# A change to a kernel

A Trainium2 kernel in Tile for eight cores. Each change is traced through the code before it is run; then its result is given, and at the end why.

## The inputs

From the reference program:

~~~python
D_MODEL = 1024
BATCH = 1
SEQ = 512
DEPTH = 1
GRID_W = 64
CTX_LEN = 256
RET_HEADS = 4
RET_QK_DIM = 256
RET_V_DIM = 512
RET_CHUNK = 128
CONV_DIM = D_MODEL
CONV_WIDTH = 31
D_FF = 2816
ROPE_BASE = 10000.0
EPS = 1e-6
N_MOD = 9
RET_QK_W = RET_HEADS * RET_QK_DIM
RET_V_W = RET_HEADS * RET_V_DIM
K0 = RET_QK_W
V0 = 2 * RET_QK_W
G0 = V0 + RET_V_W
C0 = G0 + RET_V_W
GA0 = C0 + 2 * CONV_DIM
GB0 = GA0 + D_MODEL
IN_WIDTH = GB0 + D_MODEL
IN_SPLITS = (K0, V0, G0, C0, GA0, GB0)
kernel_name = 'hybrid_retention_conformer_dit'
F32 = jnp.float32
_first_inputs = setup_float32
_narrow_inputs = setup_float32
~~~

The reference program's inputs, by name, type and shape, before any split over the cores:

~~~text
x: bfloat16 [1, 512, 1024]
c: bfloat16 [1, 1024]
ctx: bfloat16 [1, 256, 1024]
c_ctx: bfloat16 [1024]
w_mod: bfloat16 [1, 1024, 9216]
b_mod: bfloat16 [1, 9216]
norm_ffn1: bfloat16 [1, 1024]
w_ffn1_in: bfloat16 [1, 1024, 5632]
w_ffn1_out: bfloat16 [1, 2816, 1024]
norm_mix: bfloat16 [1, 1024]
w_in: bfloat16 [1, 1024, 10240]
ret_decay_f: bfloat16 [1, 4]
ret_decay_b: bfloat16 [1, 4]
ret_gn_w: bfloat16 [1, 2048]
w_ret_out: bfloat16 [1, 2048, 1024]
conv_w: bfloat16 [1, 31, 1024]
conv_b: bfloat16 [1, 1024]
conv_ln_w: bfloat16 [1, 1024]
conv_ln_b: bfloat16 [1, 1024]
w_conv_out: bfloat16 [1, 1024, 1024]
w_out: bfloat16 [1, 1024, 1024]
norm_ffn2: bfloat16 [1, 1024]
w_ffn2_in: bfloat16 [1, 1024, 5632]
w_ffn2_out: bfloat16 [1, 2816, 1024]
final_norm: bfloat16 [1024]
~~~

## The kernel

This version passes the check below. Parts that the changes do not touch are left out, as marked.

~~~python
import numpy as np
from concourse import mybir
import concourse.bass as bass
BF = mybir.dt.bfloat16
F32 = mybir.dt.float32
ACT = mybir.ActivationFunctionType
OP = mybir.AluOpType
AX = mybir.AxisListType
EPS = 1e-6
G8 = [list(range(8))]
SZ = (128, 128, 96)
LNEXP = "natural_log_exp_and_others"
SILU = "silu_and_others"
CC, CA, CB = 0, 1, 2
# ... lines 15 to 21 stand in the diff
        "w_ret_out": (None, None, e), "w_conv_out": (None, None, e),
    }
def kernel(tc, ins, outs):
    nc = tc.nc
    out = outs[0]
    ds = bass.ds
    import ml_dtypes
    bf = ml_dtypes.bfloat16
    inv = 10000.0 ** (-np.arange(0, 128, 2, dtype=np.float64) / 128.0)
    p64 = np.arange(128) % 64
    sgn = np.where(np.arange(128) < 64, -1.0, 1.0)[:, None]
    ar = np.arange(8)[None, :] * inv[p64][:, None]
# ... lines 34 to 46 stand in the diff
        hh = r // 2
        sel[r, 2 * hh: 2 * hh + 2, :] = 1.0 / 512
    sel_d = nc.inline_tensor(sel.astype(bf), name="sel_tab")
    import contextlib
    st = contextlib.ExitStack()
    with st:
        wp = st.enter_context(tc.sbuf_pool(name="w", bufs=1))
# ... lines 54 to 58 left out
            def tile(self, shape, dt, name, bufs=None, tag=None):
                if shape[-1] <= 32 and len(shape) == 2:
                    return tp_.tile(shape, dt, name=name, tag="tt", bufs=4)
                return tp_.tile(shape, dt, name=name, tag="h%d" % (2 if dt == BF else 4), bufs=3)
        tp = TP()
        bank = [0]
        def psum_at(i):
            return pp.tile([128, 512], F32, name="ps", tag="b%d" % i, bufs=1)
        def psum():
            bank[0] += 1
            return psum_at(bank[0] % 8)
        def psum_bf():
            bank[0] += 1
            return pp.tile([128, 1024], BF, name="psb", tag="b%d" % (bank[0] % 8), bufs=1)
        U1 = ap.tile([128, 3, 8, 8, 32], BF, name="U1")
        RX1 = ap.tile([128, 3, 8, 256], BF, name="RX1")
        U2 = ap.tile([128, 3, 8, 8, 32], BF, name="U2")
        WM = ap.tile([128, 8192], BF, name="WM")
        SM = ap.tile([128, 6144], BF, name="SM")
        wm0 = ap.tile([128, 2048], BF, name="wm0")
        MG0 = ap.tile([128, 8, 32], F32, name="MG0")
# ... lines 80 to 92 left out
        wm1 = WM[:, 0:7168]
# ... lines 94 to 96 left out
        SG = view(U1, 4096, 2048)[0:8].rearrange("p (a f) -> p a f", a=4)
        SL = view(RX1, 2048, 2048)[0:8].rearrange("p (a f) -> p a f", a=4)
        RXw = [RX1[:, 0], RX1[:, 2]]
        U3 = U2[:, 0:2]
        FO = view(WM, 0, 8192)[0:64].rearrange("p (r d) -> p r d", r=8)
        xc = view(SM, 0, 1024)[0:32]
        xab = view(SM, 1024, 1024)[0:64]
        xn = view(SM, 4352, 1536, True).rearrange("p (c k i) -> p c k i", c=3, k=8)
        m1 = view(SM, 5888, 224, True).rearrange("p (a b) -> p a b", b=2)
        P = view(SM, 0, 3072).rearrange("p (k f) -> p k f", k=6)
        oT = view(SM, 3072, 1024).rearrange("p (j f) -> p j f", j=2)
        rgs = view(SM, 4096, 1024).rearrange("p (j f) -> p j f", j=2)
# ... lines 109 to 122 stand in the diff
        bm = ins["b_mod"][0, :]
        rows0 = wp.tile([24, 128], BF, name="rows0")
        rows1 = wp.tile([108, 128], BF, name="rows1")
        nc.gpsimd.dma_start(out=rows0[0:16, :], in_=r128(bm[0:2048]))
        nc.gpsimd.dma_start(out=rows0[16:24, :], in_=r128(ins["norm_ffn1"][0, :]))
        dec = wp.tile([128, 2, 4], BF, name="dec")
        nc.gpsimd.dma_start(out=dec[:, 0, :], in_=ins["ret_decay_f"][0:1, :].to_broadcast([128, 4]))
        nc.gpsimd.dma_start(out=dec[:, 1, :], in_=ins["ret_decay_b"][0:1, :].to_broadcast([128, 4]))
        pid = nc.partition_id()
        hd = pid // 2
        bulk = []
        def big(eng, out_, in_, depth=2):
            i = eng.dma_start(out=out_, in_=in_)
            if len(bulk) >= depth:
# ... lines 137 to 150 stand in the diff
            big(nc.sync, w[:, 0:2, :], ins[nm][0, 0:256, :].rearrange("(t p) d -> p t d", p=128))
            nc.sync.dma_start(out=w[0:96, 2, :], in_=ins[nm][0, 256:352, :])
            return w
        w1i = load_in("w_ffn1_in")
        cc_ctx = tc.collective(replica_groups=G8, sems=31, shared_outs=[MG0[:], MG1[:], U1[:], RX1[:], U2[:], WM[:], wk[:], wv[:]])
        cc = cc_ctx.__enter__()
        semi = [0]
        def bcast(dst, src, pat, **kw):
            s = cc.sems[semi[0]]
            semi[0] += 1
            cc.remote_dma_broadcast_einops(dst, src, remote_sem=s, **{("rearrange" if "S" in pat.split("->")[0] else "repeat"): pat}, **kw)
            cc.wait_inc(s, 16, acquire=[dst])
        AG = "R p f -> S p R f"
# ... lines 164 to 167 left out
        def load_win(nm, off, n, w=None):
# ... lines 169 to 173 left out
        wq = load_win("wq", hd * 256, 256)
        wca = load_win("wca", pid * 128 + 6144, 128)
        wcg = load_win("wcg", pid * 128 + 7168, 128)
        wrg = load_win("wrg", pid * 256 + 4096, 256)
        wga = load_win("wga", pid * 128 + 8192, 128)
        wgb = load_win("wgb", pid * 128 + 9216, 128)
        epsb = wp.tile([128, 1], F32, name="epsb")
        nc.vector.memset(epsb[:], EPS)
        lnq = wp.tile([128, 1], F32, name="lnq")
        nc.vector.memset(lnq[:], float(np.log(1.0 / 16)))
# ... lines 184 to 187 left out
        cf = wp.tile([128, 2], F32, name="cf")
        nc.scalar.activation(cf[:], ccol[:], ACT.Silu)
        nc.scalar.preload_act_table_set(LNEXP)
# ... lines 191 to 210 stand in the diff
        def flat(a):
            return a.rearrange("p k i -> p (k i)")
        px2 = psum_bf()
        for k in range(8):
# ... lines 215 to 223 stand in the diff
            return sq
        def stat_mm(sq):
            p = psum()
            for k in range(8):
                nc.tensor.matmul(p[:, 0:32], onesm[:], sq[:, k * 32:(k + 1) * 32], start=(k == 0), stop=(k == 7))
            return p
        def rstd(p):
            rb = tp.tile([128, 32], F32, name="rb")
# ... lines 232 to 237 stand in the diff
            x_, y_, w_ = w[:, 0], w[:, 1], w[:, 2]
            nc.vector.tensor_scalar(x_, src, scale, EPS, op0=OP.mult, op1=OP.add)
            nc.vector.tensor_scalar(y_.bitcast(I32), x_.bitcast(I32), 1, None, op0=OP.logical_shift_right)
            nc.vector.tensor_scalar(y_.bitcast(I32), y_.bitcast(I32), -1.0, float(0x5f3759df), op0=OP.mult, op1=OP.add)
            for _ in range(2):
                nc.vector.tensor_mul(w_, y_, y_)
# ... lines 244 to 259 stand in the diff
                nc.tensor.matmul(pw[:], ident, wm0[:, 0:512], start=True, stop=True)
        warm(8)
        MS = wp.tile([128, 32], F32, name="MS")
# ... lines 263 to 280 stand in the diff
        dflat = dsel[:].rearrange("p a b -> p (a b)")
        dabs = wp.tile([128, 2], F32, name="dabs")
        lgn = wp.tile([128, 2], F32, name="lgn")
        b1 = wp.tile([128, 2], F32, name="b1")
        nc.scalar.activation(dabs[:], dflat, ACT.Abs)
        nc.scalar.activation(dabs[:], dabs[:], ACT.Exp, scale=-1.0)
        nc.scalar.activation(dabs[:], dabs[:], ACT.Ln, bias=1.0)
        nc.vector.scalar_tensor_tensor(lg[:], dflat, 0.0, dabs[:], op0=OP.min, op1=OP.subtract)
# ... lines 289 to 303 left out
        addrow("lw", r128(ins["conv_ln_w"][0, :]), 1)
        addrow("lb", r128(ins["conv_ln_b"][0, :]), 1)
        addrow("gn", r128(ins["ret_gn_w"][0, :]), 2)
        rope_t = wp.tile([128, 144], F32, name="rope_t")
        nc.gpsimd.dma_start(out=rope_t[:], in_=rope_d[:])
        selg = wp.tile([8, 128], BF, name="selg")
        nc.gpsimd.dma_start(out=selg[:], in_=sel_d[ds(pid, 1)].rearrange("r a b -> (r a) b"))
# ... lines 311 to 317 stand in the diff
                self.kind = "ps" if kind == "ps" else SHAPE[kind][0]
        KIND = {"ps": 8, "k1": 11, "k05": 10, "k4": 2, "k2": 4, "rb": 4, "hid": 3}
        SHAPE = {"f": ("k1", [128, 256], F32), "b": ("k05", [128, 256], BF), "pb": ("k4", [128, 2048], BF), "uc": ("k4", [128, 2048], BF), "cvb": ("k4", [128, 2048], BF),
                 "on": ("k2", [128, 512], F32), "ob": ("k1", [128, 512], BF), "stt": ("k2", [1, 4, 256], BF), "rb": ("rb", [128, 32], F32),
# ... lines 322 to 327 left out
        def T(eng, dur, fn, r=(), w=(), tab=None, out=0.0, rel=0.0):
# ... lines 329 to 350 left out
        def send(dst, src, pat, r, w, nbytes, strict=None):
# ... lines 352 to 355 left out
        def simulate(boosts):
# ... lines 357 to 380 left out
            TK = 3.413
# ... lines 382 to 391 left out
            while ready:
# ... lines 393 to 431 left out
                st_, t = pick
                pre = None
                if e == "act" and t.tab and t.tab != table:
                    pre = table = t.tab
                for b in t.bufs:
                    if b not in bslot:
                        _, q = slot_time(b.kind)
                        bslot[b] = q
# ... lines 440 to 446 stand in the diff
                en = st_ + dur
                for b in t.bufs:
                    nuse[b] -= 1
                    bend[b] = max(bend.get(b, 0.0), en)
                res[t.idx] = (st_, en, pre)
# ... lines 452 to 467 left out
        def late(load):
            i_ = load()
            if last_pe[0] is not None:
                tc.add_manual_dep(i_.ins, last_pe[0].ins.name, mybir.DependencyInfo(mybir.DependencyClass.Sync, mybir.DependencyReason.DATA), reason="after the exchanges")
        def run():
# ... lines 473 to 477 left out
            for t in order:
                assert all(d.idx in done for d in t.deps)
                done.add(t.idx)
                for b in t.bufs:
                    if b.t is None:
# ... lines 483 to 485 left out
                        else:
                            _, sh, dt = SHAPE[b.name]
# ... lines 488 to 491 left out
        def mm(n, cols=256):
            return n * cols * 0.000512 + 0.02
        ROWB = 128 * 512 * 8
        def ffn_in(U, ukey, wi, wkey, hid, tiles=False):
            for t in range(3):
                sz = SZ[t]
                ps = Buf("ps")
                for m in range(2):
# ... lines 500 to 506 stand in the diff
                    hb = hid.t
                    if tiles:
                        v3 = "p (r j q) -> p r j q"
                        nc.vector.tensor_mul(hb[:sz, t, :].rearrange("p (j r q) -> p r j q", j=2, r=8), ps.t[:sz, 256:512].rearrange(v3, r=8, j=2), sa.t[:sz].rearrange(v3, r=8, j=2))
                    else:
                        nc.vector.tensor_mul(hb[:sz, t, :], ps.t[:sz, 256:512], sa.t[:sz])
                T("dve", 0.34, g, r=[ps, sa], w=[(hid, t)])
# ... lines 514 to 518 left out
        def ffn_out(hid, RX, rxkey):
            pb = Buf("pb")
            for i in range(4):
                ps = Buf("ps")
                def f(i=i, ps=ps):
                    for d in range(2):
                        for t in range(3):
                            MM(ps.t[:, d * 256:(d + 1) * 256], w1o[:SZ[t], t, (2 * i + d) * 128:(2 * i + d + 1) * 128], hid.t[:SZ[t], t, :], start=(t == 0), stop=(t == 2))
                T("pe", mm(6), f, r=[(hid, t) for t in range(3)] + ["wo1"], w=[ps])
                def g(i=i, ps=ps):
                    src = ps.t[:].rearrange("p (k s i) -> p k s i", k=2, s=8)
                    dst = pbv(pb).rearrange("p s k i -> p k s i")[:, 2 * i:2 * i + 2]
                    if i % 2 == 0:
                        nc.scalar.copy(dst, src)
                    else:
                        nc.vector.tensor_copy(dst, src)
# ... lines 535 to 538 left out
            def f():
                for k in range(8):
                    MM(ps.t[:, 0:32], onesm[:], sq.t[:, k * 32:(k + 1) * 32], start=(k == 0), stop=(k == 7))
# ... lines 542 to 546 left out
        def rstd_n(ps):
            rb, res_ = Buf("rb"), {}
            def f():
                res_["v"] = rstd_v(ps.t[:, 0:32], 32)
# ... lines 551 to 554 left out
        def finish_norm(t_, rb, rbv, sh, dst, dkey, extra=(), also=()):
            T("dve", 0.34, lambda: nc.vector.tensor_mul(k3(t_), k3(t_), rbv()), r=[rb, t_], w=[t_])
            ub = Buf("b")
            T("dve", 0.34, lambda: nc.vector.tensor_add(k3(ub), k3(t_), bk(sh())), r=[t_] + list(extra), w=[ub])
            send(dst.rearrange("p r k i -> p r (k i)"), lambda: ub.t[:], AG, r=[ub], w=[dkey] + list(also), nbytes=ROWB)
        def chain1(c):
            v = 1 if c == CC else 0
            ps = Buf("ps")
            def f():
                for r in range(8):
                    MM(ps.t[:, 0:256], ident, RX1[:, c, r, :], start=(r == 0), stop=(r == 7))
            T("pe", mm(8), f, r=[("RX1", c)], w=[ps])
            rs_ = Buf("f")
            T("dve", 0.34, lambda: nc.vector.tensor_mul(k3(rs_), ps.t[:, 0:256].rearrange("p (k i) -> p k i", k=8), bk(G1h[:, v, :])), r=[ps, "mods"], w=[rs_])
            T("dve", 0.34, lambda: nc.vector.tensor_add(hc(c), hc(c), k3(rs_)), r=[rs_], w=[("h", c)])
            sq = Buf("b")
            T("act", 0.31, lambda: nc.scalar.activation(sq.t[:], flat(hc(c)), ACT.Square), r=[("h", c)], w=[sq])
            pst = stat(sq)
            t_ = Buf("f")
# ... lines 574 to 593 stand in the diff
                    nc.vector.tensor_scalar(col[:, 0:56], col[:, 0:56], 0.125, None, op0=OP.mult)
                    for o in (16, 40):
                        nc.vector.tensor_scalar(col[:, o:o + 8], col[:, o:o + 8], 0.125, None, op0=OP.add)
# ... lines 597 to 619 left out
                        nc.vector.tensor_mul(A2[:, v, :], MY[:, 16:24, v], C("nm", 0, 8))
# ... lines 621 to 626 left out
        w2 = {}
# ... lines 628 to 642 left out
        for h_ in range(2):
            load(lambda h_=h_: late(lambda: big(nc.sync, wro[:, h_ * 8:h_ * 8 + 8, :], ins["w_ret_out"][0, h_ * 1024:(h_ + 1) * 1024].rearrange("(k p) f -> p k f", p=128))), ["wro%d" % h_], 1.46, REL[0] + h_ * 1.5)
        load(lambda: late(lambda: big(nc.sync, wco[:], ins["w_conv_out"][0].rearrange("(k p) f -> p k f", p=128))), ["wco"], 1.46, REL[1])
        load(lambda: late(lambda: big(nc.sync, wo[:], ins["w_out"][0])), ["wo"], 0.75, REL[2])
# ... lines 647 to 661 stand in the diff
            def f(a=a):
                o, n = (0, 16) if a == 0 else (16, 15)
                nc.vector.tensor_mul(cdiag[:, o:o + n, :], E32.unsqueeze(1).to_broadcast([128, n, 32]), C("cw", o, n).unsqueeze(2).to_broadcast([128, n, 32]))
# ... lines 665 to 672 left out
        for hf in range(2):
            ps = Buf("ps")
            def f(hf=hf, ps=ps):
                for k in range(4):
                    for a in range(2):
                        MM(ps.t[:, k * 128:(k + 1) * 128], g2[:, a, hf * 4 + k:hf * 4 + k + 1].to_broadcast([128, 128]), ident, start=(a == 0), stop=(a == 1))
# ... lines 679 to 682 left out
                def f(t=t, hf=hf):
                    w_ = w2["o"][:SZ[t], t, hf * 512:(hf + 1) * 512]
                    nc.gpsimd.tensor_mul(w_, w_, G3B[:SZ[t], hf * 512:(hf + 1) * 512])
# ... lines 686 to 690 left out
        yp = ap.tile([128, 544], BF, name="yp")
# ... lines 692 to 698 left out
        def c0_(c):
            return (c - 1) * 256
        def proj(w, j, c, ps=None, o=0, wkey=None):
            ps = ps or Buf("ps")
            def f():
                for k in range(8):
                    MM(ps.t[:, o:o + 256], w[:, k, j * 128:(j + 1) * 128], U2[:, c, :, k, :], start=(k == 0), stop=(k == 7))
            T("pe", mm(8), f, r=[("U2", c)] + ([wkey] if wkey else []), w=[ps])
            return ps
        def rope(w, d, dkey, j, c, wkey):
# ... lines 709 to 722 stand in the diff
            T("act", 0.54, f, r=[ps], w=[sw])
            T("dve", 0.34, lambda: nc.vector.tensor_mul(v3(ta.t[:]), v3(ps.t[:, 0:256]), bc(cos)), r=[ps], w=[ta])
            T("pool", 0.68, lambda: nc.gpsimd.tensor_mul(v3(sw.t[:]), v3(sw.t[:]), bc(sin)), r=[sw], w=[sw])
            T("dve", 0.34, lambda: nc.vector.tensor_add(d[:, j, c0:c0 + 256], ta.t[:], sw.t[:]), r=[ta, sw], w=[(dkey, c, j)])
# ... lines 727 to 731 left out
                def f(j=j, ps=ps):
                    u_ = uc.t[:].rearrange("p (k f) -> p k f", k=8)
                    for k in range(8):
                        MM(ps.t[:, 0:256], u_[:, k, j * 128:(j + 1) * 128], wv[:, k, :], start=(k == 0), stop=(k == 7))
# ... lines 736 to 738 left out
        def sigm(dst, src, r, w, use):
            b = Buf("f")
            T("act", 0.27, lambda: nc.scalar.activation(b.t[:], src(), ACT.Tanh, scale=0.5), r=r, w=[b], tab="S")
            T("dve", 0.2, lambda: nc.vector.tensor_scalar(dst(b), b.t[:], 0.5, 0.5, op0=OP.mult, op1=OP.add), r=[b], w=w)
            return b
        def cv(c):
            ps = Buf("ps")
            proj(wca, 0, c, ps, 0, "wca")
            proj(wcg, 0, c, ps, 256, "wcg")
# ... lines 748 to 754 stand in the diff
                ps = proj(wrg, j, c, wkey="wrg")
                b = Buf("f")
                T("act", 0.27, lambda ps=ps, b=b: nc.scalar.activation(b.t[:], ps.t[:, 0:256], ACT.Silu), r=[ps], w=[b], tab="S")
                T("dve", 0.27, lambda j=j, b=b: nc.vector.tensor_scalar(rgs[:, j, c0:c0 + 256], b.t[:], C("gn", j), None, op0=OP.mult), r=[b], w=[("rgs", c, j)])
        def gate(w, dst, key, c):
            key_w = "w" + key
            ps = proj(w, 0, c, wkey=key_w)
            c0 = c0_(c)
# ... lines 763 to 765 left out
        for c in (CA, CB):
            for j in range(2):
                rope(wk, kT, "kT", j, c, "wk")
            for j in range(2):
                rope(wq, qT, "qT", j, c, "wq")
# ... lines 771 to 773 left out
            gate(wga, gaS, "ga", c)
            gate(wgb, gbS, "gb", c)
        for j in range(2):
# ... lines 777 to 783 stand in the diff
            p1, p2 = Buf("ps"), Buf("ps")
            nn = len(srcs)
            def f():
                for i, (b16, sq, _) in enumerate(srcs):
                    MM(p1.t[0:1, 0:256], ones1[:], b16(), start=(i == 0), stop=(i == nn - 1))
                    MM(p2.t[0:1, 0:256], ones1[:], sq.t[:], start=(i == 0), stop=(i == nn - 1))
            T("pe", mm(2 * nn), f, r=[q for s_ in srcs for q in s_[2]] + [s_[1] for s_ in srcs], w=[p1, p2])
# ... lines 791 to 794 left out
        def mean_var(Sd, key, c, sl):
            c0 = c0_(c)
            p1, p2, va = Buf("ps"), Buf("ps"), Buf("f")
            def f():
                for p, o in ((p1, 0), (p2, 2)):
                    for a in range(2):
                        MM(p.t[:, 0:256], sl, Sd[:, o + a, c0:c0 + 256], start=(a == 0), stop=(a == 1))
# ... lines 802 to 808 left out
        def retention(c):
            c0 = c0_(c)
            for kt in range(6):
                ps = Buf("ps")
                def f(kt=kt, ps=ps):
                    for j in range(2):
                        MM(ps.t[:, 0:256], kT[:, j, kt * 128:(kt + 1) * 128], qT[:, j, c0:c0 + 256], start=(j == 0), stop=(j == 1))
# ... lines 816 to 825 stand in the diff
                def f(j=j, ps=ps):
                    for kt in range(6):
                        MM(ps.t[:, 0:256], V[:, kt, j * 128:(j + 1) * 128], P[:, kt, c0:c0 + 256], start=(kt == 0), stop=(kt == 5))
                T("pe", mm(6), f, r=[("P", c, kt) for kt in range(6)] + [("V", t) for t in range(6)], w=[ps])
                T("dve", 0.34, lambda j=j, ps=ps: nc.vector.tensor_copy(oT[:, j, c0:c0 + 256], ps.t[:, 0:256]), r=[ps], w=[("oT", c, j)])
                sq = Buf("b")
                T("act", 0.27, lambda ps=ps, sq=sq: nc.scalar.activation(sq.t[:], ps.t[:, 0:256], ACT.Square), r=[ps], w=[sq])
                srcs.append((lambda j=j: oT[:, j, c0:c0 + 256], sq, [("oT", c, j)]))
            stats(srcs, c, SG, "SG")
            mu, rs_ = mean_var(SG, "SG", c, selg[:])
# ... lines 836 to 843 left out
        def convolution(c):
            c0 = c0_(c)
            if c == CA:
                pcs = [Buf("ps") for _ in range(4)]
                cvb = Buf("cvb")
                def f():
                    for t in range(31):
                        j = t % 4
                        for i in range(4):
                            q = slice(32 * i, 32 * i + 32)
                            MM(pcs[i].t[32 * j:32 * j + 32, :], cdiag[q, t, :], yp[q, t:t + 512], start=(t < 4), stop=(t >= 27), skip_group_check=True, tile_position=(32 * i, 32 * j))
                T("pe", 2.2, f, r=[("yp", "z"), ("yp", CA), ("yp", CB)] + CD, w=pcs)
                for i in range(4):
                    T("act" if i % 2 == 0 else "dve", 0.48 if i % 2 == 0 else 0.6, lambda i=i: (nc.scalar.copy if i % 2 == 0 else nc.vector.tensor_copy)(cvb.t[:, i * 512:(i + 1) * 512], pcs[i].t[:]), r=[pcs[i]], w=[(cvb, i)])
                conv_ps[0] = Buf("ps")
                def f():
                    for i in range(4):
# ... lines 861 to 867 stand in the diff
            stats([(lambda: yb16.t[:], sq, [yb16])], c, SL, "SL")
            mu, rs_ = mean_var(SL, "SL", c, onesm[0:8, :])
            yn, yb = Buf("f"), Buf("b")
            T("dve", 0.34, lambda: nc.vector.tensor_sub(yn.t[:], yv[:, c0:c0 + 256], mu.t[:, 0:256]), r=[mu, ("yv", c)], w=[yn])
            T("dve", 0.34, lambda: nc.vector.tensor_mul(yn.t[:], yn.t[:], rs_.t[:]), r=[yn, rs_], w=[yn])
            T("act", 0.49, lambda: nc.scalar.activation(yb.t[:], yn.t[:], ACT.Silu, scale=C("lw"), bias=C("lb")), r=[yn], w=[yb], tab="S")
            send(YC[:, :, c0:c0 + 256], lambda: yb.t[:], AG, r=[yb], w=[("YC", c)] + U1K, nbytes=ROWB)
# ... lines 875 to 882 left out
        def merge(c):
            c0 = c0_(c)
            pc, pr = Buf("ps"), Buf("ps")
            def f():
                for k in range(8):
                    MM(pc.t[:, 0:256], wco[:, k, :], YC[:, k, c0:c0 + 256], start=(k == 0), stop=(k == 7))
# ... lines 889 to 892 left out
                def g(j=j):
                    for r in range(8):
                        MM(pr.t[:, 0:256], wro[:, r * 2 + j, :], OG[:, r, j, c0:c0 + 256], start=(j == 0 and r == 0), stop=(j == 1 and r == 7))
# ... lines 896 to 899 left out
            for i in range(4):
                ps = Buf("ps")
                def f(i=i, ps=ps):
                    for d in range(2):
                        MM(ps.t[:, d * 256:(d + 1) * 256], wo[:, (2 * i + d) * 128:(2 * i + d + 1) * 128], mbf.t[:], start=True, stop=True)
                T("pe", mm(2), f, r=[mbf, "wo"], w=[ps])
                for d in range(2):
                    k = 2 * i + d
                    def g(k=k, d=d, ps=ps):
                        src = ps.t[:, d * 256:(d + 1) * 256].rearrange("p (s i) -> p s i", s=8)
                        if k % 2 == 0:
                            nc.scalar.mul(pbv(pb)[:, :, k, :], src, MY[:, 24 + k, 0:1])
                        else:
                            nc.vector.tensor_scalar(pbv(pb)[:, :, k, :], src, MY[:, 24 + k, 0:1], None, op0=OP.mult)
                    T("act" if k % 2 == 0 else "dve", 0.38, g, r=[ps, "MY"], w=[(pb, k)])
            send(RXw[c - 1], lambda: pb.t[:].rearrange("p (s f) -> p s f", s=8), A2A, r=[(pb, i) for i in range(8)], w=[("RXw", c), ("RX1", CC if c == CA else CB)], nbytes=ROWB)
        def norm3(c):
# ... lines 917 to 926 left out
            sq, t_ = Buf("b"), Buf("f")
# ... lines 928 to 930 left out
            rb, rv = rstd_n(pst)
# ... lines 932 to 942 left out
                    def f(j=j, hf=hf, ps=ps):
                        for t in range(3):
                            MM(ps.t[:], hid.t[:SZ[t], t, j * 128:(j + 1) * 128], w2["o"][:SZ[t], t, hf * 512:(hf + 1) * 512], start=(t == 0), stop=(t == 2))
                    T("pe", mm(3, 512), f, r=[(hid, t) for t in range(3)] + W2O, w=[ps])
                    def g(hf=hf, ps=ps, pt=pt):
                        (nc.vector.tensor_copy if hf == 0 else nc.scalar.copy)(pt.t[:, hf * 512:(hf + 1) * 512], ps.t[:])
                    T("dve" if hf == 0 else "act", 0.61 if hf == 0 else 0.49, g, r=[ps], w=[(pt, hf)])
                send(RX2[c - 1][:, j, :], lambda pt=pt: pt.t[:], "R (S q) f -> S (R q) f", r=[(pt, 0), (pt, 1)], w=[("RX2", c, j), "wk" if c == CA else "wv"], nbytes=128 * 2048)
        zt = view(SM, 0, 2048, True)[0:32].rearrange("p (a f) -> p a f", a=2)
        yo = view(SM, 2048, 1024)[0:32].rearrange("p (a f) -> p a f", a=2)
        jk = view(SM, 3072, 512)[0:32]
        def final(c, hl):
            ys = [Buf("ps"), Buf("ps")]
            for hf in range(2):
                def f(hf=hf):
                    for k in range(4):
                        for a in range(2):
                            MM(ys[hf].t[0:32, k * 128:(k + 1) * 128], k3(hl[a])[:, hf * 4 + k, :], ident, start=(k == 0 and a == 0), stop=False, skip_group_check=True)
                T("pe", mm(8, 128), f, r=list(hl), w=[ys[hf]])
                for j in range(2):
                    def f(hf=hf, j=j):
                        MM(ys[hf].t[0:32, :], cstt[:, 128 + j * 32:160 + j * 32], RX2[c - 1][:, j, hf * 512:(hf + 1) * 512], start=False, stop=(j == 1), skip_group_check=True)
                    T("pe", mm(1, 512), f, r=[("RX2", c, j)], w=[ys[hf]])
            s2 = wp.tile([32, 4], F32, name="s2_%d" % c)
            allp = [("P", c_, kt) for c_ in (CA, CB) for kt in range(6)]
# ... lines 968 to 976 stand in the diff
                def f():
                    rs_["v"] = rstd_v(s2[:, 2:3], 1, part=32, scale=1.0 / 1024)
                T("dve", 2.5, f, r=[("s2", c)], w=[("rsf", c)])
            else:
                rs_["v"] = s2[:, 3:4]
# ... lines 982 to 989 stand in the diff
                T("sp", 0.4, lambda hf=hf: nc.sync.dma_start(out=oc[:, :, hf * 512:(hf + 1) * 512], in_=FO[p0:p0 + 32, :, hf * 512:(hf + 1) * 512]), r=[("FO", c, hf)], w=[("out", c, hf)])
# ... lines 991 to 997 stand in the diff
        cc_ctx.__exit__(None, None, None)
~~~

## The check

Each version is built for the chip and then run in the instruction-level simulator with its race detector on. The run must end, and the outputs must be finite and agree with the reference within bounds. A version can fail by a data race, a semaphore race, a deadlock, NaN or inf, wrong values, a read of memory that it has not written, or a refusal by the build. The simulator fills memory that was never written with NaN and refuses most reads of bytes that still belong to an earlier tile. Tile gives a tile its slot at its first write; tiles of one tag take their slots in the order in which the code first writes them, while other ready work may be reordered; a deadlock over slots is found when the kernel is built. The race detector takes semaphore waits and drains, with what follows from them, as order. Queue order serves between TensorE's matmuls and transposes, except in the row-tile case below; on another engine it does not order a compute instruction's write after an earlier compute instruction's read, whatever the distance. It also counts as data races, when nothing orders them, two engines on one PSUM bank and 32-partition quadrant, reads included; two matmuls from different row tiles of one tiling mode into one bank and quadrant; and two Pool instructions in which different Q7 cores both read or both write the same 16 partitions, the cores being counted from each operand's start partition. A wait on an engine's compute instruction covers its earlier compute instructions. Most reads of SBUF or PSUM bytes last written under another tensor's name are refused, padding included.

## Change 1, to the kernel above

~~~diff
--- before.py
+++ after.py
@@ -15,7 +15,7 @@
 def input_shard_spec():
     e = ("core_a", "core_b", "hbm")
     return {
-        "c": (None, e), "c_ctx": (e,), "w_mod": (None, e, None), "ctx": (None, e, None),
+        "c": (None, e), "c_ctx": (e,), "w_mod": (None, e, None), "ctx": (None, e, None), "x": (None, e, None),
         "conv_b": (None, e), "conv_ln_w": (None, e), "conv_ln_b": (None, e),
         "ret_gn_w": (None, e), "conv_w": (None, None, e),
         "w_ffn1_out": (None, e, None), "w_ffn2_out": (None, e, None), "w_out": (None, e, None),
@@ -34,13 +34,14 @@
     ac = np.arange(64)[None, :] * inv[p64][:, None]
     rope = np.concatenate([np.cos(ar), np.cos(ac), sgn * np.sin(ar), sgn * np.sin(ac)], axis=1).astype(np.float32)
     rope_d = nc.inline_tensor(rope, name="rope_tab")
-    cst = np.zeros((128, 224), np.float32)
+    cst = np.zeros((128, 226), np.float32)
     cst[:, 0:128] = np.eye(128)
     for j in range(2):
         for p in range(128):
             cst[p, 128 + j * 32 + j * 16 + p % 16] = 1.0
     for p in range(128):
         cst[p, 192 + p % 32] = 1.0
+        cst[p, 224] = 32 * (p // 32)
     cst_d = nc.inline_tensor(cst.astype(bf), name="cst_tab")
     sel = np.zeros((8, 8, 128), np.float32)
     for r in range(8):
@@ -109,14 +110,15 @@
         yv = view(SM, 5120, 1024, True)
         st.enter_context(tc.manual_schedule())
         ccol = wp.tile([128, 2], BF, name="ccol")
-        cstt = wp.tile([128, 224], BF, name="cstt")
+        cstt = wp.tile([128, 226], BF, name="cstt")
         ident = cstt[:, 0:128]
+        nc.sync.dma_start(out=xab, in_=ins["x"][0])
+        nc.scalar.dma_start(out=cstt[:], in_=cst_d[:])
         for i in range(2):
             nc.sync.dma_start(out=wm0[:, i * 1024:(i + 1) * 1024], in_=ins["w_mod"][0, :, i * 1024:(i + 1) * 1024])
         nc.scalar.dma_start(out=ccol[:, 0:1], in_=ins["c"][0, :].rearrange("(a b) -> a b", b=1))
         nc.scalar.dma_start(out=ccol[:, 1:2], in_=ins["c_ctx"][:].rearrange("(a b) -> a b", b=1))
         nc.sync.dma_start(out=xc, in_=ins["ctx"][0])
-        nc.scalar.dma_start(out=cstt[:], in_=cst_d[:])
         nc.scalar.preload_act_table_set(SILU)
         def r128(t):
             return t.rearrange("(a b) -> a b", b=128)
@@ -137,14 +139,13 @@
                 tc.add_manual_dep(i.ins, bulk[-depth].ins.name, mybir.DependencyInfo(mybir.DependencyClass.Sync, mybir.DependencyReason.DATA), reason="few loads in flight")
             bulk.append(i)
             return i
-        for t in range(2):
-            nc.sync.dma_start(out=xab[t * 32:(t + 1) * 32, :], in_=ins["x"][0, ds(pid * 32 + t * 256, 32), :])
+        wparts = []
         def load_in(nm):
             w = wp.tile([128, 8, 2, 352], BF, name=nm, tag="ffn_in")
             src = ins[nm][0].rearrange("(k p) f -> p k f", p=128)
             for m in range(2):
                 for kh in range(2):
-                    big(nc.sync, w[:, kh * 4:kh * 4 + 4, m, :], src[:, kh * 4:kh * 4 + 4, ds(pid * 352 + m * 2816, 352)])
+                    wparts.append(big(nc.sync, w[:, kh * 4:kh * 4 + 4, m, :], src[:, kh * 4:kh * 4 + 4, ds(pid * 352 + m * 2816, 352)]))
             return w
         def load_out(nm):
             w = wp.tile([128, 3, 1024], BF, name=nm, tag="ffn_out")
@@ -191,20 +192,6 @@
         cs = wp.tile([128, 4], BF, name="cs")
         nc.vector.tensor_copy(cs[:, 0:2], cf[:])
         nc.vector.tensor_sub(cs[:, 2:4], cf[:], cs[:, 0:2])
-        pcol0 = psum_bf()
-        nc.tensor.transpose(pcol0[:, 0:24], rows0[:], cstt[0:24, 0:24])
-        col0 = wp.tile([128, 24], F32, name="col0")
-        nc.vector.tensor_scalar(col0[:, 0:16], pcol0[:, 0:16], 0.125, None, op0=OP.mult)
-        nc.vector.tensor_scalar(col0[:, 8:16], col0[:, 8:16], 0.125, None, op0=OP.add)
-        nc.vector.tensor_copy(col0[:, 16:24], pcol0[:, 16:24])
-        pm = psum()
-        for b in range(16):
-            nc.tensor.matmul(pm[:, 4 * b:4 * b + 4], wm0[:, b * 128:(b + 1) * 128], cs[:], start=True, stop=True)
-        m0 = wp.tile([128, 16, 2], F32, name="m0")
-        pmv = pm[:, 0:64].rearrange("p (b v) -> p b v", v=4)
-        nc.vector.tensor_add(m0[:], pmv[:, :, 0:2], col0[:, 0:16].unsqueeze(2).to_broadcast([128, 16, 2]))
-        nc.vector.tensor_add(m0[:], pmv[:, :, 2:4], m0[:])
-        bcast(MG0[:], m0[:].rearrange("p a b -> p (a b)"), AG)
         h = ap.tile([128, 3, 8, 32], F32, name="h")
         def hc(c):
             return h[:, c]
@@ -215,9 +202,6 @@
             nc.tensor.transpose(px2[:, k * 64:(k + 1) * 64], xab[:, k * 128:(k + 1) * 128], cstt[0:64, 0:64])
         for c in (CA, CB):
             nc.vector.tensor_copy(hc(c), px2[:, 0:512].rearrange("p (k c i) -> p c k i", k=8, c=2)[:, c - 1])
-        px = psum_bf()
-        for k in range(8):
-            nc.tensor.transpose(px[:, k * 32:(k + 1) * 32], xc[:, k * 128:(k + 1) * 128], cstt[0:32, 0:32])
         def square(c):
             sq = tp.tile([128, 256], BF, name="sq")
             nc.scalar.activation(sq[:], flat(hc(c)), ACT.Square)
@@ -232,6 +216,37 @@
             nc.scalar.activation(rb[:], p[:, 0:32], ACT.Ln, bias=epsb[:])
             nc.scalar.activation(rb[:], rb[:], ACT.Exp, scale=-0.5)
             return rb
+        sqs = {c: square(c) for c in (CA, CB)}
+        sts = {c: stat_mm(sqs[c]) for c in (CA, CB)}
+        pcol0 = psum_bf()
+        nc.tensor.transpose(pcol0[:, 0:24], rows0[:], cstt[0:24, 0:24])
+        col0 = wp.tile([128, 24], F32, name="col0")
+        nc.vector.tensor_scalar(col0[:, 0:16], pcol0[:, 0:16], 0.125, None, op0=OP.mult)
+        nc.vector.tensor_scalar(col0[:, 8:16], col0[:, 8:16], 0.125, None, op0=OP.add)
+        nc.vector.tensor_copy(col0[:, 16:24], pcol0[:, 16:24])
+        pm = psum()
+        for b in range(16):
+            nc.tensor.matmul(pm[:, 4 * b:4 * b + 4], wm0[:, b * 128:(b + 1) * 128], cs[:], start=True, stop=True)
+        m0 = wp.tile([128, 16, 2], F32, name="m0")
+        pmv = pm[:, 0:64].rearrange("p (b v) -> p b v", v=4)
+        nc.vector.tensor_add(m0[:], pmv[:, :, 0:2], col0[:, 0:16].unsqueeze(2).to_broadcast([128, 16, 2]))
+        m0i = nc.vector.tensor_add(m0[:], pmv[:, :, 2:4], m0[:])
+        bcast(MG0[:], m0[:].rearrange("p a b -> p (a b)"), AG)
+        def bk(a):
+            return a.unsqueeze(2).to_broadcast([128, 8, 32])
+        def bi(rb):
+            return rb[:].unsqueeze(1).to_broadcast([128, 8, 32])
+        def send_x(c, rb):
+            ub = tp.tile([128, 8, 32], BF, name="ub")
+            nc.vector.tensor_mul(ub[:], hc(c), bi(rb))
+            bcast(U1[:, c].rearrange("p r k i -> p r (k i)"), flat(ub[:]), AG)
+        for c in (CA, CB):
+            send_x(c, rstd(sts[c]))
+        px = psum_bf()
+        for k in range(8):
+            nc.tensor.transpose(px[:, k * 32:(k + 1) * 32], xc[:, k * 128:(k + 1) * 128], cstt[0:32, 0:32])
+        nc.vector.tensor_copy(flat(hc(CC)), px[:, 0:256])
+        send_x(CC, rstd(stat_mm(square(CC))))
         I32 = mybir.dt.int32
         def rstd_v(src, n, part=128, scale=1.0):
             w = tp_.tile([part, 3, n], F32, name="nw%d" % n, tag="nw%d" % n, bufs=2)
@@ -244,16 +259,6 @@
                 nc.vector.scalar_tensor_tensor(w_, w_, -0.5, x_, op0=OP.mult, op1=OP.mult)
                 nc.vector.scalar_tensor_tensor(y_, w_, 1.5, y_, op0=OP.add, op1=OP.mult)
             return y_
-        def bk(a):
-            return a.unsqueeze(2).to_broadcast([128, 8, 32])
-        def bi(rb):
-            return rb[:].unsqueeze(1).to_broadcast([128, 8, 32])
-        def shift_send(t, sh, dst):
-            ub = tp.tile([128, 8, 32], BF, name="ub")
-            nc.vector.tensor_add(ub[:], t, bk(sh))
-            bcast(dst.rearrange("p r k i -> p r (k i)"), flat(ub[:]), AG)
-        rs = {c: rstd(stat_mm(square(c))) for c in (CA, CB)}
-        nc.vector.tensor_mul(xn[:, CA], hc(CA), bi(rs[CA]))
         def warm(n):
             pw = psum()
             for _ in range(n):
@@ -263,18 +268,8 @@
         nc.vector.tensor_reduce(MS[:], MG0[:].rearrange("p r f -> p f r"), axis=AX.X, op=OP.add)
         MSv = MS[:].rearrange("p (m k v) -> p m k v", m=2, v=2)
         A1 = wp.tile([128, 2, 8], F32, name="A1")
-        for c in (CA, CB, CC):
-            v = 1 if c == CC else 0
-            if c == CC:
-                nc.vector.tensor_copy(flat(hc(CC)), px[:, 0:256])
-                rC = rstd(stat_mm(square(CC)))
-                nc.vector.tensor_mul(xn[:, CC], hc(CC), bi(rC))
-            if c == CB:
-                nc.vector.tensor_mul(xn[:, CB], hc(CB), bi(rs[CB]))
-            else:
-                nc.vector.tensor_mul(A1[:, v, :], MSv[:, 1, :, v], col0[:, 16:24])
-            nc.vector.tensor_mul(xn[:, c], xn[:, c], bk(A1[:, v, :]))
-            shift_send(xn[:, c], MSv[:, 0, :, v], U1[:, c])
+        for v in range(2):
+            nc.vector.tensor_mul(A1[:, v, :], MSv[:, 1, :, v], col0[:, 16:24])
         lg = wp.tile([128, 2], F32, name="lg")
         dsel = wp.tile([128, 2, 1], F32, name="dsel")
         nc.vector.tensor_copy(dsel[:], dec[:, :, ds(hd, 1)])
@@ -311,7 +306,7 @@
         fnw = wp.tile([32, 1024], BF, name="fnw")
         nc.gpsimd.dma_start(out=fnw[:], in_=ins["final_norm"][:].unsqueeze(0).to_broadcast([32, 1024]))
         BOOST = {}
-        REL = (33.0, 36.0, 37.5, 39.0, 43.0)
+        REL = (37.0, 40.0, 41.5, 43.0, 47.0)
         class Buf:
             def __init__(self, kind):
                 self.name, self.users, self.slot, self.t = kind, [], None, None
@@ -440,7 +435,7 @@
                         slots[b.kind][q] = b
                 dur = t.dur
                 if e == "pe":
-                    k = int((st_ + 13.1) / TK)
+                    k = int((st_ + 17.4) / TK)
                     if tick.get(k - 1, 0.0) < 1.57 and k > 4:
                         dur *= 1.6
                     tick[k] = tick.get(k, 0.0) + t.dur
@@ -500,7 +495,7 @@
                     def f(t=t, m=m, ps=ps, sz=sz):
                         for k in range(8):
                             MM(ps.t[:sz, m * 256:(m + 1) * 256], wi()[:, k, m, t * 128:t * 128 + sz], U[:, :, k, :], start=(k == 0), stop=(k == 7))
-                    T("pe", mm(8), f, r=[ukey, wkey], w=[ps])
+                    T("pe", mm(8), f, r=ukey + [wkey], w=[ps])
                 sa = Buf("f")
                 T("act", 0.27, lambda ps=ps, sa=sa, sz=sz: nc.scalar.activation(sa.t[:sz], ps.t[:sz, 0:256], ACT.Silu), r=[ps], w=[sa], tab="S")
                 def g(t=t, ps=ps, sa=sa, sz=sz):
@@ -574,20 +569,29 @@
             T("dve", 0.34, lambda: nc.vector.tensor_mul(k3(t_), hc(c), bk(A2[:, v, :])), r=[("h", c), "mods"], w=[t_])
             rb, rv = rstd_n(pst)
             finish_norm(t_, rb, rv, lambda: SH2[:, v, :], U2[:, c], ("U2", c), extra=["mods"])
-        for i_, (nm, t_) in enumerate((("wq", 13.8), ("wca", 15.6), ("wcg", 17.0), ("wrg", 18.5), ("wga", 20.0), ("wgb", 21.5))):
+        for i_, (nm, t_) in enumerate((("wq", 18.0), ("wca", 19.8), ("wcg", 21.2), ("wrg", 22.7), ("wga", 24.2), ("wgb", 25.7))):
             T("dma", 1.46, lambda: None, r=[("bulk", i_ - 2)], w=[nm, ("bulk", i_)], rel=t_, out=1.6)
         hid1 = {c: Buf("hid") for c in (CA, CB, CC)}
-        arr = {CA: 0.0, CB: 3.0, CC: 6.0}
+        arr = {CA: 0.0, CB: 2.0, CC: 5.0}
         for c in (CA, CB, CC):
-            T("x%d" % c, arr[c], lambda: None, w=[("U1", c)])
+            v = 1 if c == CC else 0
+            T("x%d" % c, arr[c], lambda: None, w=[("raw", c)])
+            for k in range(8):
+                def f(c=c, k=k, v=v):
+                    a = U1[:, c, :, k, :]
+                    if k % 2 == 0:
+                        nc.vector.tensor_scalar(a, a, A1[:, v, k:k + 1], MSv[:, 0, k, v:v + 1], op0=OP.mult, op1=OP.add)
+                    else:
+                        nc.scalar.activation(a, a, ACT.Identity, scale=A1[:, v, k:k + 1], bias=MSv[:, 0, k, v:v + 1])
+                T("dve" if k % 2 == 0 else "act", 0.2 if k % 2 == 0 else 0.33, f, r=[("raw", c)], w=[("U1", c, k)])
         for c in (CA, CB, CC):
-            ffn_in(U1[:, c], ("U1", c), lambda: w1i, "wi", hid1[c])
+            ffn_in(U1[:, c], [("U1", c, k) for k in range(8)], lambda: w1i, "wi", hid1[c])
             if c == CA:
                 pcol = Buf("ps")
                 col = wp.tile([128, 108], F32, name="col")
                 def C(nm, i=0, n=1):
                     return col[:, ROW[nm] + i:ROW[nm] + i + n]
-                T("x3", 12.0, lambda: None, w=["wm1", "rows1"])
+                T("x3", 16.2, lambda: None, w=["wm1", "rows1"])
                 T("pe", 0.1, lambda: nc.tensor.transpose(pcol.t[:].bitcast(BF)[:, 0:108], rows1[:], cstt[0:108, 0:108]), r=["rows1"], w=[pcol])
                 def f_col():
                     nc.vector.tensor_copy(col[:], pcol.t[:].bitcast(BF)[:, 0:108])
@@ -647,15 +651,18 @@
         load(lambda: late(f_w2o), ["wo1"], 2.2, REL[3])
         load(lambda: late(f_w2i), ["wi"], 4.3, REL[4])
         it, t1, e1, e2 = dtmp[:, 0:896], dtmp[:, 896:1792], dtmp[:, 1792:2432], dtmp[:, 2432:3072]
-        DS = wp.tile([128, 896], F32, name="DS")
-        DC = wp.tile([128, 640], F32, name="DC")
+        DS = wp.tile([128, 928], F32, name="DS")
+        DC = wp.tile([128, 672], F32, name="DC")
         T("pool", 0.85, lambda: nc.gpsimd.iota(it, [[1, 896]], base=-384, channel_multiplier=-1, allow_small_or_imprecise_dtypes=True), w=["wm1", "it"])
-        T("dve", 0.6, lambda: nc.vector.tensor_scalar(t1, it, lgn[:, 1:2], None, op0=OP.mult), r=["it"], w=["wm1", "t1"])
-        T("dve", 1.06, lambda: nc.vector.scalar_tensor_tensor(t1, it, lg[:, 0:1], t1, op0=OP.mult, op1=OP.min), r=["it"], w=["t1"])
-        T("act", 0.93, lambda: nc.scalar.activation(DS[:], t1, ACT.Exp, bias=lnq[:]), r=["t1"], w=["DS"], tab="L")
+        kp = wp.tile([128, 1], F32, name="kp")
+        T("dve", 0.07, lambda: nc.vector.tensor_copy(kp[:], cstt[:, 224:225]), w=["kp"])
+        T("dve", 0.6, lambda: nc.vector.tensor_scalar(DS[:, 0:896], it, kp[:], None, op0=OP.subtract), r=["it", "kp"], w=["DS"])
+        T("dve", 0.6, lambda: nc.vector.tensor_scalar(t1, DS[:, 0:896], lgn[:, 1:2], None, op0=OP.mult), r=["DS"], w=["wm1", "t1"])
+        T("dve", 1.06, lambda: nc.vector.scalar_tensor_tensor(t1, DS[:, 0:896], lg[:, 0:1], t1, op0=OP.mult, op1=OP.min), r=["DS"], w=["t1"])
+        T("act", 0.93, lambda: nc.scalar.activation(DS[:, 0:896], t1, ACT.Exp, bias=lnq[:]), r=["t1"], w=["DS"], tab="L")
         T("act", 0.81, lambda: nc.scalar.activation(e1, it[:, 0:640], ACT.Exp, bias=b1[:, 0:1], scale=lg[:, 0:1]), r=["it"], w=["wm1", "e1"], tab="L")
         T("act", 0.81, lambda: nc.scalar.activation(e2, it[:, 0:640], ACT.Exp, bias=b1[:, 1:2], scale=lgn[:, 1:2]), r=["it"], w=["wm1", "e2"], tab="L")
-        T("pool", 1.5, lambda: nc.gpsimd.tensor_add(DC[:], e1, e2), r=["e1", "e2"], w=["DC", "wm1"])
+        T("pool", 1.5, lambda: nc.gpsimd.tensor_add(DC[:, 0:640], e1, e2), r=["e1", "e2"], w=["DC", "wm1"])
         E32 = cstt[:, 192:224]
         cdiag = wp.tile([128, 31, 32], BF, name="cdiag")
         for a in range(2):
@@ -709,14 +716,13 @@
             ps = proj(w, j, c, wkey=wkey)
             c0 = c0_(c)
             sw, ta = Buf("f"), Buf("f")
-            cos = rope_t[:, 0:8] if j == 0 else rope_t[:, 8:72]
-            sin = rope_t[:, 72:80] if j == 0 else rope_t[:, 80:144]
-            if j == 0:
-                cos, sin = cos[:, c0 // 64:c0 // 64 + 4], sin[:, c0 // 64:c0 // 64 + 4]
+            a0 = (c - 1) * 32
+            cos = rope_t[:, 0:8] if j == 0 else rope_t[:, 8 + a0:40 + a0]
+            sin = rope_t[:, 72:80] if j == 0 else rope_t[:, 80 + a0:112 + a0]
             def v3(a):
-                return a.rearrange("p (r c) -> p r c", c=64)
+                return a.rearrange("p (r c) -> p r c", c=32)
             def bc(tab_):
-                return tab_.unsqueeze(2).to_broadcast([128, 4, 64]) if j == 0 else tab_.unsqueeze(1).to_broadcast([128, 4, 64])
+                return tab_.unsqueeze(2).to_broadcast([128, 8, 32]) if j == 0 else tab_.unsqueeze(1).to_broadcast([128, 8, 32])
             def f():
                 nc.scalar.copy(sw.t[0:64, :], ps.t[64:128, 0:256])
                 nc.scalar.copy(sw.t[64:128, :], ps.t[0:64, 0:256])
@@ -748,7 +754,7 @@
             b = Buf("f")
             T("act", 0.27, lambda: nc.scalar.activation(b.t[:], ps.t[:, 256:512], ACT.Tanh, scale=0.5), r=[ps], w=[b], tab="S")
             T("dve", 0.2, lambda: nc.vector.tensor_scalar(b.t[:], b.t[:], 0.5, 0.5, op0=OP.mult, op1=OP.add), r=[b], w=[b])
-            T("dve", 0.34, lambda: nc.vector.tensor_mul(yp[:, 15 + c0_(c):271 + c0_(c)], ps.t[:, 0:256], b.t[:]), r=[ps, b], w=[("yp", c)])
+            T("dve", 0.34, lambda: nc.vector.tensor_mul(yp[:, 15:527].rearrange("p (r a i) -> p a r i", r=8, a=2)[:, c - 1], ps.t[:, 0:256].rearrange("p (r i) -> p r i", r=8), b.t[:].rearrange("p (r i) -> p r i", r=8)), r=[ps, b], w=[("yp", c)])
         def rgp(c):
             c0 = c0_(c)
             for j in range(2):
@@ -777,7 +783,7 @@
             ps = proj(wk, j, CC, wkey="wk")
             T("act", 0.27, lambda j=j, ps=ps: nc.scalar.copy(kT[:, j, 512:768], ps.t[:, 0:256]), r=[ps], w=[("kT", CC, j)])
         vproj(CC)
-        U1K = [("U1", c) for c in (CA, CB, CC)]
+        U1K = [("U1", c, k) for c in (CA, CB, CC) for k in range(8)]
         def stats(srcs, c, Sd, key):
             c0 = c0_(c)
             stt = Buf("stt")
@@ -816,10 +822,15 @@
                 kc = (CA, CA, CB, CB, CC, CC)[kt]
                 T("pe", mm(2), f, r=[("kT", kc, 0), ("kT", kc, 1), ("qT", c, 0), ("qT", c, 1)], w=[ps])
                 if kt < 4:
-                    tb = DS[:, 384 - kt * 128 + c0:640 - kt * 128 + c0]
+                    o = 384 - 256 * (kt % 2) + 32 * ((c - 1) - kt // 2)
+                    tb = DS[:, o:o + 512]
                 else:
-                    tb = DC[:, 128 - (kt - 4) * 128 + c0:384 - (kt - 4) * 128 + c0]
-                T("dve", 0.34, lambda kt=kt, ps=ps, tb=tb: nc.vector.tensor_mul(P[:, kt, c0:c0 + 256], ps.t[:, 0:256], tb), r=[ps, "DS", "DC"], w=[("P", c, kt)])
+                    o = 128 - (kt - 4) * 128 + (c - 1) * 32
+                    tb = DC[:, o:o + 512]
+                def g(kt=kt, ps=ps, tb=tb):
+                    tv = tb.rearrange("p (r i) -> p r i", i=64)[:, :, 0:32]
+                    nc.vector.tensor_mul(P[:, kt, c0:c0 + 256].rearrange("p (r i) -> p r i", r=8), ps.t[:, 0:256].rearrange("p (r i) -> p r i", r=8), tv)
+                T("dve", 0.34, g, r=[ps, "DS", "DC"], w=[("P", c, kt)])
             srcs = []
             for j in range(2):
                 ps = Buf("ps")
@@ -861,7 +872,7 @@
                         MM(conv_ps[0].t[32 * i:32 * i + 32, :], E32, cvb.t[:, i * 512:(i + 1) * 512], start=True, stop=True, skip_group_check=True, tile_position=(0, 32 * i))
                 T("pe", 0.4, f, r=[(cvb, i) for i in range(4)], w=[conv_ps[0]])
             pc = conv_ps[0]
-            T("act", 0.36, lambda: nc.scalar.activation(yv[:, c0:c0 + 256], pc.t[:, c0:c0 + 256], ACT.Identity, bias=C("cb")), r=[pc], w=[("yv", c), "m1"])
+            T("act", 0.36, lambda: nc.scalar.activation(yv[:, c0:c0 + 256].rearrange("p (r i) -> p r i", r=8), pc.t[:].rearrange("p (r a i) -> p a r i", r=8, a=2)[:, c - 1], ACT.Identity, bias=C("cb")), r=[pc], w=[("yv", c), "m1"])
             yb16, sq = Buf("b"), Buf("b")
             T("dve", 0.2, lambda: nc.vector.tensor_copy(yb16.t[:], yv[:, c0:c0 + 256]), r=[("yv", c)], w=[yb16])
             T("act", 0.31, lambda: nc.scalar.activation(sq.t[:], yv[:, c0:c0 + 256], ACT.Square), r=[("yv", c)], w=[sq])
@@ -968,9 +979,13 @@
             allo = [("oT", c_, j) for c_ in (CA, CB) for j in range(2)]
             if c == CB:
                 T("act", 0.02, lambda: None, r=[(hid2[CB], t) for t in range(3)], w=[("ltab", 0)], tab="L")
-            for hf in range(2):
-                T("act", 0.6, lambda hf=hf: nc.scalar.activation(jk, ys[hf].t[0:32, :], ACT.Square, accum_out=s2[:, hf:hf + 1]), r=[ys[hf]], w=[("s2", c, hf), "jk"] + allo)
-                T("dve", 0.61, lambda hf=hf: nc.vector.tensor_mul(zt[:, hf, :], ys[hf].t[0:32, :], fnw[:, hf * 512:(hf + 1) * 512]), r=[ys[hf]], w=[("z", hf)] + allp)
+            T("act", 0.6, lambda: nc.scalar.activation(jk, ys[0].t[0:32, :], ACT.Square, accum_out=s2[:, 0:1]), r=[ys[0]], w=[("s2", c, 0), "jk"] + allo)
+            if c == CA:
+                T("act", 0.6, lambda: nc.scalar.activation(jk, ys[1].t[0:32, :], ACT.Square, accum_out=s2[:, 1:2]), r=[ys[1]], w=[("s2", c, 1), "jk"] + allo)
+                T("dve", 0.61, lambda: nc.vector.tensor_mul(zt[:, 0, :], ys[0].t[0:32, :], fnw[:, 0:512]), r=[ys[0]], w=[("z", 0)] + allp)
+            else:
+                T("dve", 0.62, lambda: nc.vector.scalar_tensor_tensor(zt[:, 0, :], ys[1].t[0:32, :], 1.0, ys[1].t[0:32, :], op0=OP.mult, op1=OP.mult, accum_out=s2[:, 1:2]), r=[ys[1]], w=[("s2", c, 1), ("z", 0)] + allp)
+            T("dve", 0.61, lambda: nc.vector.tensor_mul(zt[:, 1, :], ys[1].t[0:32, :], fnw[:, 512:1024]), r=[ys[1]] + ([("s2", c, 1)] if c == CB else []), w=[("z", 1)] + allp)
             T("dve", 0.1, lambda: nc.vector.tensor_add(s2[:, 2:3], s2[:, 0:1], s2[:, 1:2]), r=[("s2", c, 0), ("s2", c, 1)], w=[("s2", c)])
             rs_ = {}
             if c == CA:
@@ -982,8 +997,11 @@
                 T("act", 0.19, lambda: nc.scalar.activation(s2[:, 3:4], s2[:, 2:3], ACT.Ln, bias=epsb[0:32, :], scale=1.0 / 1024), r=[("s2", c)], w=[("rsf", c)], tab="L")
                 T("act", 0.1, lambda: nc.scalar.activation(s2[:, 3:4], s2[:, 3:4], ACT.Exp, scale=-0.5), w=[("rsf", c)], tab="L")
             p0 = (c - 1) * 32
-            oc = out[0].rearrange("(c r p) d -> c p r d", c=2, r=8)[c - 1]
-            T("dve", 0.41, lambda: nc.vector.tensor_scalar(yo[:, 0, :], zt[:, 0, :], rs_["v"], None, op0=OP.mult), r=[("z", 0), ("rsf", c)], w=[("yo", 0)] + allp)
+            oc = out[0].rearrange("(r c p) d -> c p r d", c=2, r=8)[c - 1]
+            if c == CA:
+                T("dve", 0.41, lambda: nc.vector.tensor_scalar(yo[:, 0, :], zt[:, 0, :], rs_["v"], None, op0=OP.mult), r=[("z", 0), ("rsf", c)], w=[("yo", 0)] + allp)
+            else:
+                T("dve", 0.62, lambda: nc.vector.scalar_tensor_tensor(yo[:, 0, :], ys[0].t[0:32, :], rs_["v"], fnw[:, 0:512], op0=OP.mult, op1=OP.mult), r=[ys[0], ("rsf", c)], w=[("yo", 0)] + allp)
             T("act", 0.62, lambda: nc.scalar.mul(yo[:, 1, :], zt[:, 1, :], rs_["v"]), r=[("z", 1), ("rsf", c)], w=[("yo", 1)] + allp)
             for hf in range(2):
                 send(FO[p0:p0 + 32, :, hf * 512:(hf + 1) * 512], lambda hf=hf: yo[:, hf, :], AG, r=[("yo", hf)], w=[("FO", c, hf), ("OG", CA), ("OG", CB)], nbytes=ROWB // 2)
@@ -991,7 +1009,7 @@
         hid2 = {}
         for c in (CA, CB):
             hid2[c] = Buf("hid")
-            ffn_in(U3[:, c - 1], ("U3", c), lambda: w2["i"], "wi", hid2[c], tiles=True)
+            ffn_in(U3[:, c - 1], [("U3", c)], lambda: w2["i"], "wi", hid2[c], tiles=True)
             ffn2_out(hid2[c], c)
             final(c, hl3[c])
         run()
~~~

### Trace

1. Hunks in order.
 - Shard spec: `x` is split over eight cores on its token axis.
 - `cst`/`cstt` grow from 224 to 226 columns; column 224 holds `32 * (p // 32)`.
 - The `xab` load becomes one DMA of the shard. `wparts` only collects load handles.
 - The prologue is reordered: x statistics come first, then MG0, then raw normalized rows go into U1 through `send_x`.
 - `xn` is no longer used, and A1 is computed after MG0.
 - `REL`, `17.4`, `18.0`, `arr` and `16.2` are schedule constants.
 - `ffn_in` takes a list of keys, and U1 is scaled in place per k on DVE or ACT.
 - DS and DC become 928 and 672 wide, and `kp` is new.
 - Rope, `yp`, the P tables, the `yv` view and `oc` follow the new token order.
 - `final` for CB uses two `scalar_tensor_tensor` instructions.

2. Token order. Core r now holds tokens 64r to 64r+63, and half a = c-1 holds 64r+32a+i. `xab` has 64 partitions and the shard has 512/8 = 64 rows, so shapes agree. The transpose lands k*64 + a*32 + i, which the copy splits with `(k c i)`. The store uses `"(r c p) d -> c p r d"`, the same order. Closed.

3. Are PSUM banks and slots of the reordered prologue safe? If nothing earlier takes a bank, the tiles px2, two statistics, pcol0, pm, px, statistic CC and `pw` take tags b1 to b7 and b0. No bank is shared among them. Tag h2 (three slots) receives sq CA, sq CB, ub CA, ub CB, sq CC, ub CC. ub CB reuses sq CA's slot, whose reader `stat_mm` is already issued. ub CC waits at most for the local read of the CA broadcast, also already issued. No cycle follows.

4. Broadcasts. The old order was MG0, CA, CB, CC, and the new order is the same, so semaphore indices 0 to 3 keep their users. Each core sends MG0 before it depends on anyone's MG0. `bk`, `bi` and `rstd` are defined before `send_x`. `onesm` is made in omitted lines before the first hunk's statistics, since neither the printed old lines nor any line between the old and new first use makes it.

5. In-place scaling of U1. `a = U1[:, c, :, k, :]` is [128, 8, 32], with partition equal to the feature inside block k. A1 is `MSv[:, 1, :, v] * col0[:, 16:24]`, and the shift is `MSv[:, 0, k, v:v + 1]`. Both are fp32 [128,1], and two DVE pointer scalars in one instruction must have the same dtype. Source and destination are exactly the same pattern, so no partial overlap arises for a two-port mode. The value h*rstd*A1 + shift equals the old one apart from one extra bf16 rounding. `ffn_in` reads all eight keys, and both printed calls pass lists.

6. Could another core's YC or SG write into U1 meet these new writes? The scaling of a block precedes the matmuls that read it, and `U1K` now names all 24 keys. Any order that covered the matmul reads covers these writes too. The body of `send` is left out, so nothing more is claimed.

7. DS table. Key tile kt, partition p, holds token 256(kt%2) + 32(kt//2) + p + 32(p//32). `it` at x is x - 384 - p, and subtracting `kp` gives the rest. With o = 384 - 256(kt%2) + 32((c-1) - kt//2), column o + 64r + i gives query minus key. First case: kt=0, CA, o=384, last read 384+448+31 = 863. Greatest case: CB, kt=0, o=416, last read 895, inside the written 896. Least case: kt=3, CA, o=96. Columns 896 to 927 only bound the slice, because `[:, :, 0:32]` drops them.

8. DC: o is at most 160, last read 160+479 = 639, inside the written 640. Context tokens keep their order, so the unadjusted `it` is right there. `kp` is copied from `cstt` after its DMA. The values 0, 32, 64 and 96 are exact in bf16.

9. Rope. The 8 rows r have one angle each, broadcast over 32 columns. Column angles are `8 + a0:40 + a0` with a0 = 0 or 32, and sines end at 144, the table's width. Closed.

10. Convolution. `yp[:, 15:527]` as (r a i) with half c-1 puts token 64r+32a+i at its natural place. The conv matmuls wait for both halves, and `yv` picks the same interleaving out of the natural 512 columns. Closed.

11. `final`, CA. ACT squares ys[0] then ys[1] into `jk`, and DVE forms z0 and z1. Each DVE instruction has one PSUM tensor input (`ys`) and one SBUF input (`fnw`). Same form as before.

12. `final`, CB. The sum of squares of the second half moves to DVE:
 `nc.vector.scalar_tensor_tensor(zt[:, 0, :], ys[1].t[0:32, :], 1.0, ys[1].t[0:32, :], ..., accum_out=s2[:, 1:2])`.
 Where do the two tensor inputs lie? `ys = [Buf("ps"), Buf("ps")]`, and kind `"ps"` is the PSUM bank kind that the matmuls above write. Both inputs are therefore PSUM tensors, and neither is a pointer scalar.

13. Is that operand pair legal? The Trainium skill's PSUM page allows a VectorE instruction at most one tensor input from PSUM. Given two, the chip reads the second as zeros and reports no error. The exceptions are pointer scalars and two match-instruction pairs, which this is not. Identical addresses are not an exception. The prologue's `m0` sum keeps to the rule, since each of its two adds has one PSUM view and one SBUF operand.

14. Consequence if the instruction ran as the chip does: every product is 0 and s2[:,1] is 0. s2[:,2] is then only the first half's sum. With halves of similar energy, rstd for CB is about 1.41 times too large, and half of the output rows are wrong. A build check on operand memory would stop the kernel before any of this.

15. Remaining `final` accesses. The new `yo[:, 0, :]` instruction reads ys[0] (PSUM) and `fnw` (SBUF), one PSUM input, so it is legal. z1 waits for `("s2", c, 1)`. zt[:, 0] is only a dump for CB. ACT on ys[0] and DVE on ys[1] are in different banks.

16. Weighing. The token permutation, tables, slots and broadcasts close. One fault stands on every schedule: two PSUM tensor inputs in one VectorE instruction, an operand the hardware rules do not allow. A refusal at build would be met first. Wrong values in the CB rows are the alternative if nothing checks the operands. The forecast is a refusal, with doubt over whether the rule is enforced at build, in the simulator, or in neither.

Verdict before the run: the build refuses it (chance of passing: 27 in 100).

### Result

The version was refused by the build.

~~~text
AssertionError: scalar_tensor_tensor: in0 and in1 cannot both be in PSUM; an instruction reads at most one non-scalar input from PSUM (copy one to SBUF first)
~~~

## Trying a fix

Steps 12 and 13 found this fault: the message's `in0` and `in1` are the two `ys[1].t[0:32, :]` operands in the CB branch of `final`. A repair can put one in SBUF. `zt[:, 0, :]` is free for CB, so it can hold the copy and keep the square on DVE.

~~~diff
--- before.py
+++ after.py
@@ -985,5 +985,6 @@
                 T("dve", 0.61, lambda: nc.vector.tensor_mul(zt[:, 0, :], ys[0].t[0:32, :], fnw[:, 0:512]), r=[ys[0]], w=[("z", 0)] + allp)
             else:
-                T("dve", 0.62, lambda: nc.vector.scalar_tensor_tensor(zt[:, 0, :], ys[1].t[0:32, :], 1.0, ys[1].t[0:32, :], op0=OP.mult, op1=OP.mult, accum_out=s2[:, 1:2]), r=[ys[1]], w=[("s2", c, 1), ("z", 0)] + allp)
+                T("dve", 0.61, lambda: nc.vector.tensor_copy(zt[:, 0, :], ys[1].t[0:32, :]), r=[ys[1]], w=[("z", 0)] + allp)
+                T("dve", 0.62, lambda: nc.vector.scalar_tensor_tensor(zt[:, 0, :], ys[1].t[0:32, :], 1.0, zt[:, 0, :], op0=OP.mult, op1=OP.mult, accum_out=s2[:, 1:2]), r=[ys[1], ("z", 0)], w=[("s2", c, 1), ("z", 0)] + allp)
             T("dve", 0.61, lambda: nc.vector.tensor_mul(zt[:, 1, :], ys[1].t[0:32, :], fnw[:, 512:1024]), r=[ys[1]] + ([("s2", c, 1)] if c == CB else []), w=[("z", 1)] + allp)
             T("dve", 0.1, lambda: nc.vector.tensor_add(s2[:, 2:3], s2[:, 0:1], s2[:, 1:2]), r=[("s2", c, 0), ("s2", c, 1)], w=[("s2", c)])
~~~

The product now reads one PSUM tensor and its fp32 copy in SBUF, so the refused pair is gone and the squares are unchanged. The output covers the second input exactly, element for element, and Tile orders the copy before it. No slot or bank is added. The remaining risks are a fault that the refusal hid, such as a race in the reordered prologue, and a different order from the one added task. The closed steps of the trace outweigh these. Chance of passing: 80 in 100.

The patched version passed the check.

The run confirms that one copy in SBUF removes the refused operand pair, and that no fault hidden by the refusal stops the check; the patched version was not run on a chip. The patch cures the fault. It keeps the square on DVE and adds one more DVE pass over `ys[1]`, ahead of the `zt[:, 1, :]` product. That the copy is fp32 is inferred from the `True` and the sizes in `zt = view(SM, 0, 2048, True)`, because the body of `view` is left out. ACT squaring `ys[1]`, as for `c == CA`, is another place to mend. No run tested a hunk alone.

## Why change 1 failed

The rule that decides the case is in the assertion, and the Trainium skill's PSUM page states the same limit for VectorE. The same address given twice does not lift it. Before the change, ACT squared each half with one tensor input, and DVE multiplied `ys[hf]` in PSUM by `fnw` in SBUF, so no instruction there had two inputs from PSUM.

On a chip. The build refuses this version, so no program exists and nothing reaches a chip.

The trace in hindsight. The forecast was right, for the right cause. Step 12 found the operand pair and step 13 the rule that decides it; step 15 rightly cleared the `yo` instruction, which the patched version keeps.

Step 3 rested on an "if" about earlier bank use, step 4 on omitted lines for `onesm`, and step 6 left the body of `send` open.

The result settles step 16's doubt: this limit is enforced at build. The patched version keeps the token order, the DS and DC tables, the in-place U1 scaling and the reordered broadcasts, and it passed with them together in the simulator.

To carry over. When a sum of squares of a matmul result is moved from a one-input ACT Square to a two-input VectorE instruction, check where both tensor inputs lie: the same PSUM tile passed twice still counts as two PSUM inputs.
